# A change to a kernel

A Trainium2 kernel in raw Bass. Each change is traced through the code before it is run; then its result is given, and at the end why.

## The inputs

From the reference program:

~~~python
D_MODEL = 1024
BATCH = 1
SEQ = 1024
DEPTH = 1
DEC_BATCH = 8
DEC_SEQ = 16
PAST_LEN = 1024
CHUNK = 64
D_RNN = 1024
N_LRU_BLOCKS = 16
LRU_BLOCK = D_RNN // N_LRU_BLOCKS
CONV_W = 4
LRU_C = 8.0
SB_HEADS = 4
SB_HEAD_DIM = 128
SB_WIDTH = SB_HEADS * SB_HEAD_DIM
Q_BLOCK = 128
KEY_BLOCK = 128
ML_HEADS = 4
ML_QK_DIM = 64
ML_V_DIM = 128
ML_QK_WIDTH = ML_HEADS * ML_QK_DIM
ML_V_WIDTH = ML_HEADS * ML_V_DIM
N_BRANCH = 3
N_EXPERTS = 32
TOP_K = 4
D_FF = 512
SWIGLU_LIMIT = 7.0
SWIGLU_ALPHA = 1.702
MAX_GROUP_BLOCK = 1024
D_PLE = 256
DN_ALPHA = (2 * DEPTH) ** 0.25
DN_BETA = (8 * DEPTH) ** -0.25
LN_EPS = 1e-5
IN_WIDTHS = (D_RNN, D_RNN, SB_WIDTH, SB_WIDTH, SB_WIDTH, ML_QK_WIDTH, ML_QK_WIDTH,
             ML_V_WIDTH, ML_V_WIDTH, ML_HEADS, ML_HEADS, N_BRANCH * D_MODEL)
N_IN = sum(IN_WIDTHS)
F_GATE_OFF = sum(IN_WIDTHS[:10])
F32 = jnp.float32
kernel_name = 'hybrid_streaming_encoder_step'
~~~

The reference program's inputs, by name, type and shape:

~~~text
x_prompt: float32 [1, 1024, 1024]
x_sample: float32 [8, 16, 1024]
cache_sb_k: float32 [1, 8, 1024, 4, 128]
cache_sb_v: float32 [1, 8, 1024, 4, 128]
state_conv: float32 [1, 8, 3, 1024]
state_lru: float32 [1, 8, 1024]
state_mlstm_c: float32 [1, 8, 4, 64, 128]
state_mlstm_n: float32 [1, 8, 4, 64]
state_mlstm_m: float32 [1, 8, 4]
p_prompt: float32 [1, 1, 1024, 256]
p_sample: float32 [1, 8, 16, 256]
w_in: float32 [1, 1024, 8200]
b_in: float32 [1, 8200]
conv_w: float32 [1, 4, 1024]
conv_b: float32 [1, 1024]
lru_wr: float32 [1, 16, 64, 64]
lru_br: float32 [1, 1024]
lru_wi: float32 [1, 16, 64, 64]
lru_bi: float32 [1, 1024]
lru_lambda: float32 [1, 1024]
ml_norm_g: float32 [1, 512]
w_pa: float32 [1, 1024, 1024]
w_pb: float32 [1, 512, 1024]
w_pc: float32 [1, 512, 1024]
w_out: float32 [1, 1024, 1024]
ln1_g: float32 [1, 1024]
ln1_b: float32 [1, 1024]
router_w: float32 [1, 1024, 32]
router_b: float32 [1, 32]
exp_w1: float32 [1, 32, 1024, 1024]
exp_b1: float32 [1, 32, 1024]
exp_w2: float32 [1, 32, 512, 1024]
exp_b2: float32 [1, 32, 1024]
ple_w: float32 [1, 256, 1024]
ple_gate_w: float32 [1, 1024, 1024]
ple_gate_b: float32 [1, 1024]
ln2_g: float32 [1, 1024]
ln2_b: float32 [1, 1024]
~~~

## The kernel

This version passes the check below. Parts that the changes do not touch are left out, as marked.

~~~python
from contextlib import ExitStack, contextmanager
import numpy as np
import concourse.bass as bass
from concourse import mybir
F32 = mybir.dt.float32
I32 = mybir.dt.int32
U32 = mybir.dt.uint32
F32R = mybir.dt.float32r
ALU = mybir.AluOpType
ACT = mybir.ActivationFunctionType
AX_X = mybir.AxisListType.X
P = 128
# ... lines 13 to 15 left out
NB, LS = 8, 16
TS = NB * LS
T = TP + TS
NT = T // P
# ... lines 20 to 23 left out
H = 4
HD = 128
# ... lines 26 to 40 left out
NSLOT = T * TOPK + NE * SLOTS
# ... lines 42 to 48 left out
    def sem(name):
        owned.append(nc.alloc_semaphore(name))
        return owned[-1]
# ... lines 52 to 56 left out
class WeightStream:
# ... lines 58 to 68 left out
        sem = ctx.enter_context(stage_semaphores(nc))
# ... lines 70 to 83 left out
    def a_high_part(self, act, n):
# ... lines 85 to 87 left out
        self.nc.scalar.copy(self.a_hi[:, (n + 2) % 3], self.a_raw[:, n % 3]).then_inc(self.a_high, 1)
    def a_low_part(self, dve, n):
        dve.wait_ge(self.a_high, n + 1)
        self.nc.vector.tensor_tensor(self.a_lo[:, (n + 2) % 3], self.a_raw[:, n % 3],
                                     self.a_hi[:, (n + 2) % 3].bitcast(F32), ALU.subtract).then_inc(self.a_split, 1)
# ... lines 93 to 102 left out
    def high_part(self, act, q):
# ... lines 104 to 113 left out
        self.nc.scalar.copy(self.hi[:, self.slot(q), :], self.raw[:, (q + 2) % 6, :]).then_inc(self.v_high, 1)
    def low_part(self, dve, q):
        dve.wait_ge(self.v_high, q + 1)
        self.nc.vector.tensor_tensor(self.lo[:, self.slot(q), :], self.raw[:, (q + 2) % 6, :],
                                     self.hi[:, self.slot(q), :].bitcast(F32), ALU.subtract).then_inc(self.v_split, 1)
def stage_front(nc, g, x_hi, x_lo, stream):
    with ExitStack() as ctx:
        sem = ctx.enter_context(stage_semaphores(nc))
        x = ctx.enter_context(nc.sbuf_tensor("x_tokens", [P, NT, D], F32))
        rows = ctx.enter_context(nc.sbuf_tensor("vector_rows", [P, P], F32))
# ... lines 124 to 126 left out
        masks = sem("c_masks")
# ... lines 128 to 167 left out
        def _(pool):
            pool.memset(g.ident[:], 0.0).then_inc(filled, 1)
            pool.wait_ge(filled, 1)
            pool.affine_select(out=g.ident[:], in_=g.ident[:], compare_op=ALU.not_equal, fill=1.0,
                               base=0, pattern=[[-1, P]], channel_multiplier=1).then_inc(ident_ready, 1)
# ... lines 173 to 178 left out
            pool.memset(g.sel[:], 0.0).then_inc(filled, 1)
            pool.wait_ge(filled, len(fills) + 2)
            pool.affine_select(out=g.tri_neg[:], in_=g.tri_neg[:], compare_op=ALU.is_ge, fill=0.0,
                               base=0, pattern=[[-1, P]], channel_multiplier=1)
            pool.affine_select(out=g.tri_before[:], in_=g.tri_before[:], compare_op=ALU.is_ge, fill=0.0,
                               base=-1, pattern=[[1, P]], channel_multiplier=-1)
            pool.affine_select(out=g.strict[:], in_=g.strict[:], compare_op=ALU.is_ge, fill=0.0,
                               base=-1, pattern=[[1, P]], channel_multiplier=-1)
            pool.affine_select(out=g.strict_s[:], in_=g.strict_s[:], compare_op=ALU.is_ge, fill=0.0,
                               base=-1, pattern=[[1, P]], channel_multiplier=-1).then_inc(masks, 1)
            pool.affine_select(out=g.causal[:], in_=g.causal[:], compare_op=ALU.is_ge, fill=NEG,
                               base=0, pattern=[[1, P]], channel_multiplier=-1)
            pool.affine_select(out=g.causal_s[:], in_=g.causal_s[:], compare_op=ALU.is_ge, fill=NEG,
                               base=0, pattern=[[1, P]], channel_multiplier=-1).then_inc(masks, 1)
            pool.affine_select(out=g.sel[:], in_=g.sel[:], compare_op=ALU.not_equal, fill=1.0,
                               base=0, pattern=[[-1, H], [0, P]], channel_multiplier=1)
            pool.wait_ge(masks, 2)
            for tile, fill in ((g.strict_s, 0.0), (g.causal_s, NEG)):
                view = tile[:].rearrange("s (b t) -> s b t", t=LS)
                pool.affine_select(out=view, in_=view, compare_op=ALU.is_ge, fill=fill, base=0,
                                   pattern=[[-LS, NB], [0, LS]], channel_multiplier=1)
        @block.tensor
        def _(pe):
            pe.wait_ge(ident_ready, 1)
            for n, (i, q) in enumerate(units):
# ... lines 204 to 210 left out
                if n == 9:
                    pe.wait_ge(rows_in, 16 * len(loads))
                    nc.tensor.transpose(g.bank[6][:, 0:P], rows[:], g.ident[:]).then_inc(row_turned, 1)
# ... lines 214 to 218 left out
        def _(act):
            for n in range(len(units)):
                act.wait_ge(turned, n + 1)
                nc.scalar.copy(part(x_hi, n), bank(n)).then_inc(high, 1)
# ... lines 223 to 241 left out
def stage_lru(nc, g, x_hi, x_lo, stream):
    order = [("x", 0)] + [piece for m in range(DT) for piece in (("x", m + 1), ("g", m)) if piece[1] < DT]
    at = {piece: n for n, piece in enumerate(order)}
    with ExitStack() as ctx:
        sem = ctx.enter_context(stage_semaphores(nc))
        def sb(name, shape, dt=F32):
# ... lines 248 to 463 left out
        def _(dve):
# ... lines 465 to 528 left out
            nc.vector.tensor_tensor(g.coef[:], g.coef[:], sp_e[:], ALU.subtract).then_inc(lam_sp, 1)
# ... lines 530 to 555 left out
def stage_ml_project(nc, g, x_hi, x_lo, turn, m, stream):
    NBK, R = 6, 3
# ... lines 558 to 560 left out
    with ExitStack() as ctx:
        sem = ctx.enter_context(stage_semaphores(nc))
        def sb(name, shape, dt=F32):
# ... lines 564 to 612 left out
        def parts(row):
# ... lines 614 to 616 left out
        def _(sp):
# ... lines 618 to 633 left out
            sp.dma_start(bias[:].rearrange("p a n -> p (a n)"),
                         g.b_in[0:1, O_MV:O_MV + 1024].broadcast_to([P, 1024])).then_inc(bias_in, 16)
            sp.dma_start(norm_g[:], g.ml_norm_g.broadcast_to([P, 512])).then_inc(norm_in, 16)
# ... lines 637 to 773 left out
        def _(dve):
            count = [0]
            def link(ins):
                count[0] += 1
                ins.then_inc(step, 1)
                dve.wait_ge(step, count[0])
# ... lines 780 to 816 left out
            nc.vector.tensor_tensor(wg_lo[:], w_gates[:].rearrange("p k a c -> p k (a c)"), wg_hi[:].bitcast(F32),
                                    ALU.subtract).then_inc(gates_split, 1)
# ... lines 819 to 849 left out
        def _(act):
# ... lines 851 to 864 left out
            nc.scalar.copy(wg_hi[:], w_gates[:].rearrange("p k a c -> p k (a c)")).then_inc(gates_high, 1)
# ... lines 866 to 903 left out
def stage_sb_project(nc, g, x_hi, x_lo, qT, kT, v_tok, k_new, v_new, stream):
    NBK, B = 6, 3 * DT
    w_hi, w_lo = stream.hi, stream.lo
    with ExitStack() as ctx:
        sem = ctx.enter_context(stage_semaphores(nc))
        def sb(name, shape, dt=F32):
# ... lines 910 to 922 left out
        def _(sp):
            kp, vp = (t[0, 0].rearrange("(i p) h d -> i p (h d)", p=P) for t in (g.o_k_p, g.o_v_p))
            ks, vs = (t[0].rearrange("b t h d -> (b t) (h d)") for t in (g.o_k_s, g.o_v_s))
            sp.dma_start(bias[:].rearrange("p a n -> p (a n)"),
                         g.b_in[0:1, O_SK:O_SK + 1024].broadcast_to([P, 1024])).then_inc(bias_in, 16)
# ... lines 928 to 945 left out
        def _(pe):
            def turn_k(i):
# ... lines 948 to 950 left out
                for h in range(H):
                    last = nc.tensor.transpose(g.bank[6 + i % 2][:, h * P:(h + 1) * P],
                                               k_tok[:, i % 2, h * P:(h + 1) * P], g.ident[:])
# ... lines 954 to 991 left out
        def _(dve):
            def move(n):
# ... lines 994 to 998 left out
                out = (v_tok[:, i, :] if i < NT - 1 else v_new[:]) if s else k_tok[:, i % 2, :]
# ... lines 1000 to 1012 left out
        def _(act):
            def move_kT(i):
                act.wait_ge(k_turned, i + 1)
                nc.scalar.copy(kT[:, :, i * P:(i + 1) * P] if i < NT - 1 else k_new[:],
# ... lines 1017 to 1027 left out
            for c, (lo, hi) in enumerate(CHUNKS3):
                for h in range(H):
                    n = 2 * NT + c * H + h
                    act.wait_ge(prod, n + 1)
                    nc.scalar.activation(qT[:, h, lo:hi], g.bank[n % NBK][:, 0:CHUNK3], ACT.Identity,
                                         bias=g.qbias[:, h:h + 1], scale=SB_SCALE).then_inc(q_moved, 1)
class CacheRing:
    KR, VR = 4, 4
    def __init__(self, nc, ctx, g):
        self.close = ctx.close
        self.units = [(p, half, par) for p in range(NB // 2) for half in (1, 0) for par in range(2)]
        self.kv = [t[0].rearrange("b (j p) h d -> b p j (h d)", p=P) for t in (g.cache_k, g.cache_v)]
        self.kc = ctx.enter_context(nc.sbuf_tensor("cached_k", [P, self.KR, KB // 2, 512], F32, side="right"))
        self.vc = ctx.enter_context(nc.sbuf_tensor("cached_v", [P, self.VR, KB // 2, 512], F32, side="right"))
        sem = ctx.enter_context(stage_semaphores(nc))
# ... lines 1043 to 1045 left out
        p, half, par = self.units[u]
        return self.kv[t][2 * p + par][:, half * (KB // 2):(half + 1) * (KB // 2), :]
    def load_k(self, sp, u):
        sp.dma_start(self.kc[:, u % self.KR], self.source(0, u)).then_inc(self.k_in[u % self.KR], 16)
    def load_v(self, sp, v):
        sp.dma_start(self.vc[:, v % self.VR], self.source(1, v)).then_inc(self.v_in[v % self.VR], 16)
    def load_ahead(self, sp):
        for u in range(self.KR):
# ... lines 1054 to 1060 stand in the diff
    group_of = [[i for i, (m, lo, hi) in enumerate(groups) if m == n] for n in range(N)]
    with ExitStack() as ctx:
        sem = ctx.enter_context(stage_semaphores(nc))
        def sb(name, shape):
            return ctx.enter_context(nc.sbuf_tensor(name, shape, F32))
        stay = sb("p_stick_left", [P, R, TP])
        w = sb("sb_weights", [P, R, TP])
        wT = sb("sb_weightsT", [P, WR, 512])
        z_ready = sem("p_z_ready")
        sig_ready = sem("p_sig_ready")
        masked = sem("p_masked")
        scan_ready = sem("p_scan_ready")
        w_ready = sem("p_w_ready")
        w_turned = sem("p_w_turned")
# ... lines 1075 to 1080 stand in the diff
        @block.sync
        def _(sp):
            cache.load_ahead(sp)
        @block.tensor
        def _(pe):
            def z(n):
                h, qb = units[n]
                keys = (qb + 1) * P
                if n >= 2:
                    pe.wait_ge(sig_ready, n - 1)
                for lo in range(0, keys, 512):
                    hi = min(lo + 512, keys)
                    last = nc.tensor.matmul(z_bank(n)[:, lo:hi], qT[:, h, qb * P:(qb + 1) * P], kT[:, h, lo:hi],
                                            start=True, stop=True)
                last.then_inc(z_ready, 1)
            def turn(n):
                pe.wait_ge(w_ready, n + 1)
                for i in group_of[n]:
# ... lines 1099 to 1101 left out
                    for j in range(lo, hi):
                        last = nc.tensor.transpose(g.bank[4 + i % 2][:, (j - lo) * P:(j - lo + 1) * P],
                                                   w[:, n % R, j * P:(j + 1) * P], g.ident[:])
                    last.then_inc(w_turned, 1)
            def pv(n):
# ... lines 1107 to 1109 left out
                for i in group_of[n]:
                    _, lo, hi = groups[i]
                    pe.wait_ge(w_moved, i + 1)
                    for j in range(lo, hi):
                        last = nc.tensor.matmul(g.bank[6 + n % 2][:, 0:P], v_tok[:, j, h * P:(h + 1) * P],
# ... lines 1115 to 1125 left out
        def _(act):
# ... lines 1127 to 1132 left out
                nc.scalar.activation(w[:, n % R, 0:keys], z_bank(n)[:, 0:keys], ACT.Sigmoid).then_inc(sig_ready, 1)
            def move_w(n):
                for i in group_of[n]:
                    m, lo, hi = groups[i]
                    act.wait_ge(w_turned, i + 1)
                    if i >= WR:
                        act.wait_ge(pv_done, groups[i - WR][0] + 1)
# ... lines 1140 to 1151 stand in the diff
                    part = tile[:, n % R, qb * P:(qb + 1) * P]
                    last = pool.affine_select(out=part, in_=part, compare_op=ALU.is_ge, fill=fill, base=-1,
                                              pattern=[[-1, P]], channel_multiplier=1)
                last.then_inc(masked, 1)
        @block.vector
        def _(dve):
            one = g.ones[:, 0:1]
            def scan(n):
# ... lines 1160 to 1162 left out
                nc.vector.tensor_tensor_scan(part, part, one.broadcast_to([P, keys]), 1.0, ALU.mult, ALU.mult
# ... lines 1164 to 1166 left out
                                        ALU.mult).then_inc(w_ready, 1)
            def move_y(n):
                h, qb = units[n]
                dve.wait_ge(pv_done, n + 1)
                nc.vector.tensor_copy(qT[:, h, qb * P:(qb + 1) * P], g.bank[6 + n % 2][:, 0:P]).then_inc(y_moved, 1)
            for s in range(N + LAG + 1):
                if s >= LAG + 1:
# ... lines 1174 to 1179 stand in the diff
    units = cache.units
    F, U, KR, VR = len(phases), len(units), cache.KR, cache.VR
    HW = HALF * P
    with ExitStack() as ctx:
        sem = ctx.enter_context(stage_semaphores(nc))
        def sb(name, shape):
            return ctx.enter_context(nc.sbuf_tensor(name, shape, F32))
        kc, vc, k_in, v_in = cache.kc, cache.vc, cache.k_in, cache.v_in
# ... lines 1188 to 1225 left out
        def _(sp):
            for s in range(U + 3):
                if KR <= s < U:
                    sp.wait_ge(k_turned, H * (s - KR + 1))
                    cache.load_k(sp, s)
                if s >= 3 + VR:
                    v = s - 3
                    sp.wait_ge(pv_done, (v - VR) // 2 + 1)
                    cache.load_v(sp, v)
        @block.gpsimd
        def _(pool):
# ... lines 1237 to 1239 left out
            for par in range(2):
                last = pool.tensor_copy(qz[:, :, par::2, par * LS:(par + 1) * LS],
                                        qT[:, :, TP:T].rearrange("p h (b t) -> p h b t", t=LS)[:, :, par::2, :])
            last.then_inc(qz_ready, 1)
            pool.affine_select(out=seg[:], in_=seg[:], compare_op=ALU.is_ge, fill=0.0, base=0,
                               pattern=[[-LS, NB]], channel_multiplier=1).then_inc(zeroed, 1)
            pool.wait_ge(zeroed, 3)
            pool.affine_select(out=seg[:], in_=seg[:], compare_op=ALU.is_ge, fill=0.0, base=LS - 1,
                               pattern=[[LS, NB]], channel_multiplier=-1).then_inc(seg_ready, 1)
            pool.memset(y_rows[:], 0.0).then_inc(zeroed, 1)
        @block.tensor
        def _(pe):
            def turn_k(u, h):
# ... lines 1253 to 1257 left out
                for j in range(HALF):
                    last = nc.tensor.transpose(g.bank[4 + h % 2][:, j * P:(j + 1) * P],
                                               kc[:, u % KR, j, h * P:(h + 1) * P], g.ident[:])
# ... lines 1261 to 1273 left out
            def turn_w(f):
# ... lines 1275 to 1282 left out
                for j in range(HALF):
                    c = (half * HALF + j) * P
                    last = nc.tensor.transpose(g.bank[6][:, j * P:(j + 1) * P], w[:, p % 2, c:c + P], g.ident[:])
# ... lines 1286 to 1316 left out
            nc.tensor.transpose(g.bank[6][:, 0:P], g.strict_s[:], g.ident[:]).then_inc(mask_turned, 1)
# ... lines 1318 to 1350 left out
        def move_turned(eng, copy, u, h):
# ... lines 1352 to 1354 left out
            copy(kcT[:, u % 2, h, :], g.bank[4 + h % 2][:]).then_inc(k_moved[h % 2], 1)
        @block.scalar
        def _(act):
# ... lines 1358 to 1365 left out
            def move_w(f):
# ... lines 1367 to 1369 left out
                nc.scalar.copy(wT[:, f % 2].rearrange("p j r -> p (j r)"), g.bank[6][:]).then_inc(w_moved, 1)
            for s in range(U + 6):
# ... lines 1372 to 1380 left out
                if s == 3:
                    act.wait_ge(new_turned, 1)
                    nc.scalar.copy(wnT[:].rearrange("p g r -> p (g r)"), g.bank[6][:]).then_inc(new_moved, 1)
# ... lines 1384 to 1464 left out
def stage_mlstm(nc, g, m, ycT, load_ahead):
    U, S_IN, E_M, G_W = range(4)
    A = HD + 1
    with ExitStack() as ctx:
        sem = ctx.enter_context(stage_semaphores(nc))
# ... lines 1470 to 1483 left out
        num = sb("num", [P, H, A])
        den = sb("den", [P, 3, H])
# ... lines 1486 to 1528 left out
        def _(sp):
            sp.dma_start(n_rows[:], g.state_n[0].rearrange("b (q two) d -> (b q) (two d)", two=2)).then_inc(n_in, 16)
            for n, (first, end) in enumerate(GROUPS):
# ... lines 1532 to 1536 left out
                sp.dma_start(m.kT[:, :, cols], g.mkT_d.rearrange("a p t -> p a t")[:, :, cols]
# ... lines 1538 to 1540 left out
                for i in range(first, end):
                    last = sp.dma_start(m.v_aug[:, i, :, 0:HD], g.mv_d[i].rearrange("p (h e) -> p h e", h=H))
                    last.then_inc(tiles_in[n], 16)
            for two in range(2):
                r = slice(64 * two, 64 * two + 64)
                for pair in range(2):
                    sp.dma_start(cs[r, :, pair, 0:HD], g.state_c[0, :, 2 * pair + two].rearrange("b d e -> d b e")
# ... lines 1548 to 1551 left out
            for two in range(2):
                r = slice(64 * two, 64 * two + 64)
                sp.dma_start(g.o_c_p[0, 0, two::2].rearrange("q d e -> d q e"), c_state[r, :, 0:HD]
                             ).then_inc(states_out, 16)
                sp.dma_start(g.o_n_p[0, 0, two::2].rearrange("q d -> d q"), c_state[r, :, HD],
                             allow_slow_non_contiguous=True).then_inc(states_out, 16)
            for part in range(2):
                b = slice(4 * part, 4 * part + 4)
                sp.wait_ge(c_ready, 8 + 4 * part + 4)
                for two in range(2):
                    r = slice(64 * two, 64 * two + 64)
                    for pair in range(2):
                        sp.dma_start(g.o_c_s[0, b, 2 * pair + two].rearrange("b d e -> d b e"), cs[r, b, pair, 0:HD]
# ... lines 1565 to 1569 left out
        def _(pool):
# ... lines 1571 to 1574 left out
            pool.affine_select(out=seg[:], in_=seg[:], compare_op=ALU.is_ge, fill=0.0, base=0,
                               pattern=[[-LS, NB]], channel_multiplier=1).then_inc(filled, 1)
            pool.wait_ge(filled, 3)
            pool.affine_select(out=seg[:], in_=seg[:], compare_op=ALU.is_ge, fill=0.0, base=LS - 1,
                               pattern=[[LS, NB]], channel_multiplier=-1).then_inc(filled, 1)
            for i in range(NT):
# ... lines 1581 to 1590 left out
                pool.tensor_tensor(kg[:, i % 2].rearrange("p (h d) -> p h d", h=H),
                                   m.k_tok[:, i, :].rearrange("p (h d) -> p h d", h=H),
                                   m.cols[:, G_W, i, :].unsqueeze(2).broadcast_to([P, H, QD]),
                                   ALU.mult).then_inc(kg_ready, 1)
            pool.wait_ge(kg_ready, NT)
            pool.wait_ge(filled, 4)
            for b in range(NB):
                last = pool.tensor_scalar(kgb[:, b], kg[:, (NT - 1) % 2], seg[:, b:b + 1], None, ALU.mult)
            last.then_inc(kg_ready, 1)
        @block.tensor
# ... lines 1601 to 1613 stand in the diff
                if i < 2:
                    pe.wait_ge(blank, 2 + 2 * i)
                if i:
                    pe.wait_ge(wqk_ready, i)
                for h in range(H):
                    last = nc.tensor.matmul(g.bank[1][:, h * P:(h + 1) * P], m.kT[:, h // 2, cols],
                                            m.qz[:, h, cols], start=True, stop=True)
                last.then_inc(s_bank, 1)
            scores(0)
            pe.wait_ge(n_in, 16)
            nc.tensor.transpose(g.bank[5][:, 0:2 * NB], n_rows[:], g.ident[0:2 * NB, 0:2 * NB]).then_inc(n_turned, 1)
# ... lines 1625 to 1682 left out
            nc.tensor.transpose(g.bank[5][0:2 * NB, 0:P], cs[:, :, :, HD].rearrange("p b q -> p (b q)"), g.ident[:]
                                ).then_inc(n_turned, 1)
            for i in range(NT):
# ... lines 1686 to 1688 left out
                for h in range(H):
                    last = nc.tensor.transpose(g.bank[2 + i % 2][:, h * P:(h + 1) * P],
                                               hc[:, i, h * P:(h + 1) * P], g.ident[:])
                last.then_inc(yc_turned, 1)
        @block.scalar
        def _(act):
# ... lines 1695 to 1725 left out
            nc.scalar.copy(n_rows[:], g.bank[5][0:2 * NB, 0:P]).then_inc(n_moved, 1)
# ... lines 1727 to 1729 left out
            for i in range(NT):
# ... lines 1731 to 1733 left out
                nc.scalar.copy(ycT[:, :, i * P:(i + 1) * P],
                               g.bank[2 + i % 2][:].rearrange("p (h t) -> p h t", h=H)).then_inc(yc_moved, 1)
        @block.vector
        def _(dve):
            count = [0]
            def link(ins):
                count[0] += 1
                ins.then_inc(step, 1)
                dve.wait_ge(step, count[0])
# ... lines 1743 to 1752 left out
            nc.vector.memset(m.v_aug[:, :, :, HD:HD + 1], 1.0).then_inc(ones_ready, 1)
            dve.wait_ge(n_turned, 1)
            nc.vector.tensor_copy(cs[:, :, :, HD].rearrange("p b q -> p (b q)"), g.bank[5][:, 0:2 * NB]
# ... lines 1756 to 1763 left out
            def add_inter(i):
                dve.wait_ge(inter_ready, i + 1)
                dve.wait_ge(intra_prod, i + 1)
                for pair in range(2):
                    last = nc.vector.tensor_tensor(num[:, 2 * pair:2 * pair + 2, :].rearrange("p h a -> p (h a)"),
                                                   inter[:, 2 * pair:2 * pair + 2, :].rearrange("p h a -> p (h a)"),
                                                   g.bank[4 + pair][:, 0:2 * A], ALU.add)
# ... lines 1771 to 1778 stand in the diff
                                             den[:, 2].unsqueeze(2).broadcast_to([P, H, HD]), ALU.mult))
                for h in range(H):
                    last = nc.vector.bn_stats(stats[:, i, h, :], hc[:, i, h * P:(h + 1) * P])
                link(last)
                for h in range(H):
                    last = nc.vector.bn_aggr(mv[:, i, h, :], stats[:, i, h, :])
                if i == NT - 1:
# ... lines 1786 to 1812 left out
            def normalize(i):
                for h in range(H):
                    part = hc[:, i, h * P:(h + 1) * P]
                    last = nc.vector.tensor_scalar(part, part, mv[:, i, h, 0:1], rstd[:, i, h, :], ALU.subtract,
# ... lines 1817 to 1827 left out
class MixInputs:
    def __init__(self, nc, ctx, sem, g):
        def sb(name, shape):
            return ctx.enter_context(nc.sbuf_tensor(name, shape, F32))
# ... lines 1832 to 1858 left out
class OutInputs:
    WR = 3
    def __init__(self, nc, ctx, sem, g):
        self.w = ctx.enter_context(nc.sbuf_tensor("w_out_piece", [P, self.WR, 512], F32, side="right"))
# ... lines 1863 to 1868 left out
def stage_mix(nc, g, mixT, yb, yc, early, out_early):
# ... lines 1870 to 1873 left out
    with ExitStack() as ctx:
        sem = ctx.enter_context(stage_semaphores(nc))
        def sb(name, shape, dt=F32):
            return ctx.enter_context(nc.sbuf_tensor(name, shape, dt))
# ... lines 1878 to 1881 left out
        xa, wg, wp, x_in, wg_in, wp_in = early.xa, early.wg, early.wp, early.x_in, early.wg_in, early.wp_in
# ... lines 1883 to 1949 left out
        def _(act):
            def x_high_part(c):
                if c:
                    act.wait_ge(gate_prod, U * c)
                for k in range(DT):
                    if k % 4 == 0:
                        act.wait_ge(x_in[k // 4], 16 * (c + 1))
                    nc.scalar.copy(x_hi[:, k, :], xa[:, k, :]).then_inc(x_high, 1)
            def y_high_part(n):
# ... lines 1959 to 1963 left out
                for k in range(H):
                    nc.scalar.copy(y_hi[:, to + k, :], src[:, first + k, cols]).then_inc(y_high, 1)
            def gate_w_high_part(n):
                act.wait_ge(wg_in[n % 2], 16 * (n // 2 + 1))
                nc.scalar.copy(wg_hi[:, n % 2], wg[:, n % 2]).then_inc(wg_high, 1)
            def proj_w_high_part(n):
                kn = SRC[units[n][1]][1]
                act.wait_ge(wp_in[n % 2], 16 * (n // 2 + 1))
                nc.scalar.copy(wp_hi[:, n % 2, 0:kn, :], wp[:, n % 2, 0:kn, :]).then_inc(wp_high, 1)
# ... lines 1973 to 1993 left out
        def _(dve):
            def x_low_part(c):
                for k in range(DT):
                    dve.wait_ge(x_high, DT * c + k + 1)
                    nc.vector.tensor_tensor(x_lo[:, k, :], xa[:, k, :],
                                            x_hi[:, k, :].bitcast(F32), ALU.subtract).then_inc(x_split, 1)
            def y_low_part(n):
# ... lines 2001 to 2004 left out
                for k in range(H):
                    dve.wait_ge(y_high, done + k + 1)
                    nc.vector.tensor_tensor(y_lo[:, to + k, :], src[:, first + k, cols],
                                            y_hi[:, to + k, :].bitcast(F32), ALU.subtract).then_inc(y_split, 1)
            def gate_w_low_part(n):
                dve.wait_ge(wg_high, n + 1)
                nc.vector.tensor_tensor(wg_lo[:, n % 2], wg[:, n % 2], wg_hi[:, n % 2].bitcast(F32),
                                        ALU.subtract).then_inc(wg_split, 1)
            def proj_w_low_part(n):
                kn = SRC[units[n][1]][1]
                dve.wait_ge(wp_high, n + 1)
                nc.vector.tensor_tensor(wp_lo[:, n % 2, 0:kn, :], wp[:, n % 2, 0:kn, :],
                                        wp_hi[:, n % 2, 0:kn, :].bitcast(F32), ALU.subtract).then_inc(wp_split, 1)
# ... lines 2018 to 2042 left out
def stage_out(nc, g, mixT, x1T, early, load_ahead):
    R, WR = 3, OutInputs.WR
    w, w_in = early.w, early.w_in
    pieces = [(half, k) for half in range(2) for k in range(DT)]
    with ExitStack() as ctx:
        sem = ctx.enter_context(stage_semaphores(nc))
        def sb(name, shape, dt=F32):
# ... lines 2050 to 2083 left out
        def _(sp):
# ... lines 2085 to 2088 left out
            for i in range(NT):
# ... lines 2090 to 2094 left out
                if i == 0:
                    for a, v in enumerate((g.ln1_g, g.ln1_b)):
                        sp.dma_start(norm[:, a, :], v.broadcast_to([P, D])).then_inc(norm_in, 16)
# ... lines 2098 to 2133 left out
        def _(dve):
            def mix_low_part(i):
                dve.wait_ge(m_high, i + 1)
                nc.vector.tensor_tensor(m_lo[:, i % 2], mixT[:, :, i * P:(i + 1) * P], m_hi[:, i % 2].bitcast(F32),
                                        ALU.subtract).then_inc(m_split, 1)
            def w_low_part(n):
# ... lines 2140 to 2142 left out
                nc.vector.tensor_tensor(w_lo[:, k, cols], w[:, n % WR, :], w_hi[:, k, cols].bitcast(F32),
                                        ALU.subtract).then_inc(w_split, 1)
# ... lines 2145 to 2176 left out
        def _(act):
# ... lines 2178 to 2183 left out
            def mix_high_part(i):
                if i >= 2:
                    act.wait_ge(prod, 2 * i - 2)
                nc.scalar.copy(m_hi[:, i % 2], mixT[:, :, i * P:(i + 1) * P]).then_inc(m_high, 1)
            mix_high_part(0)
            for n, (half, k) in enumerate(pieces):
                act.wait_ge(w_in[n % WR], 16 * (n // WR + 1))
                nc.scalar.copy(w_hi[:, k, half * 512:(half + 1) * 512], w[:, n % WR, :]).then_inc(w_high, 1)
# ... lines 2192 to 2222 left out
class RouteInputs:
# ... lines 2224 to 2238 left out
        rows = self.g.p_prompt[0, 0, i * P:(i + 1) * P, :] if i < NT - 1 else self.g.p_sample[0].rearrange(
            "b t d -> (b t) d")
        sp.dma_start(self.p_tok[:, i % 3, :], rows).then_inc(self.p_in[i % 3], 16)
    def load_ahead(self, sp):
        sp.dma_start(self.rw[:], self.g.router_w[0].rearrange("(k p) e -> p k e", p=P)).then_inc(self.rw_in, 16)
        sp.dma_start(self.rb[:], self.g.router_b.broadcast_to([P, NE])).then_inc(self.rw_in, 16)
# ... lines 2245 to 2248 left out
def stage_route(nc, g, x1T, early):
    R = 3
    rw, rb, wr, p_tok, rw_in, w_in, p_in = (early.rw, early.rb, early.wr, early.p_tok, early.rw_in, early.w_in,
                                            early.p_in)
    with ExitStack() as ctx:
        sem = ctx.enter_context(stage_semaphores(nc))
        def sb(name, shape, dt=F32):
# ... lines 2256 to 2272 left out
        before = sb("picked_before_tile", [P, NT + 1, NE])
# ... lines 2274 to 2280 left out
        fill = sb("unused_slots", [P, NSLOT // 64, 2], I32)
# ... lines 2282 to 2351 left out
        def _(sp):
# ... lines 2353 to 2360 left out
            sp.dma_start(bg[:], g.ple_gate_b.broadcast_to([P, D])).then_inc(bg_in, 16)
# ... lines 2362 to 2381 left out
        def _(pool):
# ... lines 2383 to 2386 left out
            pool.memset(fill[:, :, 0], T).then_inc(b2_clear, 1)
            pool.wait_ge(b2_clear, 3)
            pool.memset(fill[:, :, 1], 0).then_inc(ids_ready, 1)
# ... lines 2390 to 2412 left out
        def _(pe):
# ... lines 2414 to 2488 left out
            for a in range(2):
                for r, (lo, rows) in enumerate(SLOT_ROWS):
                    nc.tensor.transpose(g.bank[a][0:rows, r * 64:r * 64 + MAXBLK], table_f[:, a, lo:lo + rows],
                                        g.ident[0:MAXBLK, 0:MAXBLK]).then_inc(table_turned, 1)
        @block.scalar
        def _(act):
            def rows_high(n):
# ... lines 2496 to 2498 left out
                nc.scalar.copy(x_hi[:, n % 2], x1T[:, :, i * P:(i + 1) * P]).then_inc(x_high, 1)
            def weight_high(n):
# ... lines 2501 to 2506 left out
                nc.scalar.copy(w_hi[:, n % PIECES, :], wr[:, n % PIECES, :]).then_inc(w_high, 1)
# ... lines 2508 to 2511 left out
            for c, (lo, hi) in enumerate(CHUNKS3):
                act.wait_ge(logit_sum, c + 1)
                nc.scalar.copy(lgT[:, lo:hi], g.bank[3 + c][0:NE, 0:CHUNK3]).then_inc(logit_moved, 1)
# ... lines 2515 to 2523 left out
            nc.scalar.copy(b2_hi[:], b2_raw[:]).then_inc(b2_high, 1)
            act.wait_ge(b2_clear, 2)
            nc.scalar.copy(b2_p[0:2 * NE, :], b2_raw[0:2 * NE, :]).then_inc(b2_split, 1)
# ... lines 2527 to 2557 left out
        def _(dve):
            count = [0]
            def link(ins):
                count[0] += 1
                ins.then_inc(step, 1)
                dve.wait_ge(step, count[0])
            def rows_low(n):
                i, half = units[n]
                dve.wait_ge(x_high, n + 1)
                nc.vector.tensor_tensor(x_lo[:, n % 2], x1T[:, :, i * P:(i + 1) * P], x_hi[:, n % 2].bitcast(F32),
                                        ALU.subtract).then_inc(x_split, 1)
            def weight_low(n):
                dve.wait_ge(w_high, n + 1)
                nc.vector.tensor_tensor(w_lo[:, n % PIECES, :], wr[:, n % PIECES, :],
                                        w_hi[:, n % PIECES, :].bitcast(F32), ALU.subtract).then_inc(w_split, 1)
# ... lines 2573 to 2593 left out
            def pick():
# ... lines 2595 to 2604 left out
                nc.vector.tensor_tensor(g.gates[:].rearrange("p (i k) -> p i k", k=TOPK), top[:, :, 0:TOPK],
                                        top[:, :, 0:1].broadcast_to([P, NT, TOPK]),
                                        ALU.subtract).then_inc(diff_ready, 1)
# ... lines 2608 to 2627 left out
                nc.vector.tensor_tensor(b2_p[2 * NE:3 * NE, :], b2_raw[2 * NE:3 * NE, :],
                                        b2_hi[2 * NE:3 * NE, :].bitcast(F32), ALU.subtract).then_inc(b2_split, 1)
# ... lines 2630 to 2633 left out
            nblk, upto, base, one = (blocks[:, a, :] for a in range(4))
# ... lines 2635 to 2697 left out
            for c in range(5):
# ... lines 2699 to 2701 left out
                nc.vector.tensor_tensor(pT_lo[:, :, part],
                                        g.bank[6 + c % 2][:].rearrange("p (k t) -> p k t", k=2)[:, :, 0:n * P],
                                        pT_hi[:, :, part].bitcast(F32), ALU.subtract).then_inc(p_moved, 1)
# ... lines 2705 to 2723 left out
def stage_experts(nc, g):
# ... lines 2725 to 2729 left out
    with ExitStack() as ctx:
        sem = ctx.enter_context(stage_semaphores(nc))
        def sb(name, shape, dt=F32):
# ... lines 2733 to 2837 left out
        def _(pool):
# ... lines 2839 to 2854 left out
            def w1_last_low_part(m):
                wait(w1_high, 4 * m + FT)
                pool.tensor_tensor(w1_chunk(w1_lo, FT - 1), w1_chunk(w1, FT - 1),
                                   w1_chunk(w1_hi, FT - 1).bitcast(F32), ALU.subtract).then_inc(w1_last_split, 1)
# ... lines 2859 to 2943 left out
        def _(act):
            def w1_high_part(f, m):
# ... lines 2946 to 2949 left out
                nc.scalar.copy(w1_chunk(w1_hi, f), w1_chunk(w1, f)).then_inc(w1_high, 1)
# ... lines 2951 to 2959 left out
            def step(n, par, ahead):
                n4 = 4 * n
                for f in range(FT):
# ... lines 2963 to 2973 left out
                    nc.scalar.copy(w2_hi[:, f, :], w2[:, f, :]).then_inc(w2_high, 1)
                    act.wait_ge(act_ready, n4 + f + 1)
                    nc.scalar.copy(act_hi[:, f, :], act_t[:, f % 2, :]).then_inc(act_high, 1)
# ... lines 2977 to 2996 left out
        def _(dve):
            def w1_low_part(f, m4):
                dve.wait_ge(w1_high, m4 + f + 1)
                nc.vector.tensor_tensor(w1_chunk(w1_lo, f), w1_chunk(w1, f), w1_chunk(w1_hi, f).bitcast(F32),
                                        ALU.subtract).then_inc(w1_split, 1)
            def rows_low_part(par, m, q):
                dve.wait_ge(t_high, 4 * m + q + 1)
                hi, lo = (xgT[:, par, 2 * q:2 * q + 2, a, :] for a in range(2))
                nc.vector.tensor_tensor(lo, g.bank[q % 2][:].rearrange("p (k s) -> p k s", k=2)[:, :, 0:SLOTS],
                                        hi.bitcast(F32), ALU.subtract).then_inc(t_moved, 1)
# ... lines 3007 to 3011 left out
            def step(n, par, ahead):
# ... lines 3013 to 3020 left out
                for f in range(FT):
# ... lines 3022 to 3035 left out
                    nc.vector.tensor_tensor(w2_lo[:, f, :], w2[:, f, :],
                                            w2_hi[:, f, :].bitcast(F32), ALU.subtract).then_inc(w2_split, 1)
# ... lines 3038 to 3055 left out
def stage_combine(nc, g):
    with ExitStack() as ctx:
        sem = ctx.enter_context(stage_semaphores(nc))
# ... lines 3059 to 3078 left out
        def _(sp):
            for i in range(NT):
                sp.dma_start(res[:, i, :], g.residual_d[i * P:(i + 1) * P, :]).then_inc(res_in[i], 16)
                if i == 0:
                    for a, v in enumerate((g.ln2_g, g.ln2_b)):
                        sp.dma_start(norm[:, a, :], v.broadcast_to([P, D])).then_inc(norm_in, 16)
# ... lines 3085 to 3128 left out
def build_program(nc, i, o):
# ... lines 3130 to 3147 left out
    with ExitStack() as ctx:
        def sb(name, shape, dt=F32):
            return ctx.enter_context(nc.sbuf_tensor(name, shape, dt))
        g.pair = bank_pairs(nc, ctx)
        g.bank = [g.pair[i // 2][:, i % 2, :] for i in range(8)]
        g.ident, g.eps = sb("ident", [P, P]), sb("ln_eps", [P, 1])
# ... lines 3154 to 3158 left out
        with ExitStack() as trunk:
            def tb(name, shape):
                return trunk.enter_context(nc.sbuf_tensor(name, shape, F32))
            g.ones, g.neg_ones, g.tri_neg, g.tri_before = (
                tb(n, [P, P]) for n in ("ones", "neg_ones", "tri_neg", "tri_before"))
            g.strict, g.strict_s, g.causal, g.causal_s = (
                tb(n, [P, P]) for n in ("strict", "strict_s", "causal", "causal_s"))
            g.sel = tb("head_selector", [H, H, P])
# ... lines 3167 to 3172 left out
            with ExitStack() as early:
                m = Shared()
                with ExitStack() as attend:
                    with ExitStack() as split:
                        x_hi = split.enter_context(nc.sbuf_tensor("xT_high", [P, DT, T], F32R, side="right"))
                        x_lo = split.enter_context(nc.sbuf_tensor("xT_low", [P, DT, T], F32R, side="right"))
# ... lines 3179 to 3181 left out
                        m.w = early.enter_context(nc.sbuf_tensor("ml_w_row", [H, T], F32))
                        m.cols = early.enter_context(nc.sbuf_tensor("ml_cols", [P, 4, NT, H], F32))
                        m.s_old = early.enter_context(nc.sbuf_tensor("ml_s_old", [P, H, 16], F32))
                        late = early.enter_context(ExitStack())
                        qT = late.enter_context(nc.sbuf_tensor("qT_then_yb", [P, H, T], F32))
                        stage_ml_project(nc, g, x_hi, x_lo, qT, m, stream)
                        k_new = attend.enter_context(nc.sbuf_tensor("sb_k_new", [P, H, TS], F32))
                        v_new = attend.enter_context(nc.sbuf_tensor("sb_v_new", [P, 512], F32))
                        prompt = attend.enter_context(ExitStack())
# ... lines 3191 to 3198 stand in the diff
                ycT = late.enter_context(nc.sbuf_tensor("ycT", [P, H, T], F32))
                sem = early.enter_context(stage_semaphores(nc))
                mix_early = MixInputs(nc, late, sem, g)
                with ExitStack() as recur:
                    def rb(name, shape):
                        return recur.enter_context(nc.sbuf_tensor(name, shape, F32))
# ... lines 3205 to 3210 stand in the diff
                    stage_mix(nc, g, xT, qT, ycT, mix_early, out_early)
                    late.close()
                    sem = early.enter_context(stage_semaphores(nc))
                    route = RouteInputs(nc, early, sem, g)
                    stage_out(nc, g, xT, xT, out_early, route.load_ahead)
                stage_route(nc, g, xT, route)
        stage_experts(nc, g)
        stage_combine(nc, g)
def kernel(**inputs):
# ... lines 3220 to 3226 left out
    shapes = ((1, TP, D), (NB, LS, D), (1, 1, TP, H, HD), (1, 1, TP, H, HD), (1, 1, CW - 1, D), (1, 1, D),
              (1, 1, H, QD, HD), (1, 1, H, QD), (1, 1, H), (1, NB, LS, H, HD), (1, NB, LS, H, HD),
              (1, NB, CW - 1, D), (1, NB, D), (1, NB, H, QD, HD), (1, NB, H, QD), (1, NB, H))
    nc = bacc.Bacc("TRN2", target_bir_lowering=False, num_devices=1)
    arrays = {f"in_{name}": np.ascontiguousarray(inputs[name]) for name in names}
    ins = [nc.dram_tensor(name, a.shape, mybir.dt.from_np(a.dtype), kind="ExternalInput").ap()
           for name, a in arrays.items()]
    outs = [nc.dram_tensor(f"out_{n}", shape, F32, kind="ExternalOutput").ap() for n, shape in enumerate(shapes)]
# ... lines 3235 to 3237 left out
~~~

## The check

Each version is built for the chip and then run in the instruction-level simulator with its race detector on. The run must end, and the outputs must be finite and agree with the reference within bounds. A version can fail by a data race, a semaphore race, a deadlock, NaN or inf, wrong values, a read of memory that it has not written, or a refusal by the build. The simulator fills memory that was never written with NaN and refuses most reads of bytes that still belong to an earlier tile.

## Change 1, to the kernel above

~~~diff
--- before.py
+++ after.py
@@ -1054,7 +1054,7 @@
             self.load_k(sp, u)
         for v in range(self.VR):
             self.load_v(sp, v)
-def stage_sb_prompt(nc, g, qT, kT, v_tok, cache):
+def stage_sb_prompt(nc, g, qT, kT, v_tok, cache, m):
     units = [(h, qb) for h in range(H) for qb in (4, 3, 5, 2, 6, 1, 7, 0)]
     N, LAG, R, WR = len(units), 3, 4, 4
     groups = [(n, lo, min(lo + 4, qb + 1)) for n, (h, qb) in enumerate(units) for lo in range(0, qb + 1, 4)]
@@ -1075,6 +1075,10 @@
         w_moved = sem("p_w_moved")
         pv_done = sem("p_pv_done")
         y_moved = sem("p_y_moved")
+        rest = ctx.enter_context(nc.sbuf_tensor("ml_w_row_rest", [H, T], F32R))
+        parts_zeroed = sem("p_parts_zeroed")
+        parts_high = sem("p_parts_high")
+        parts_left = sem("p_parts_left")
         block = ctx.enter_context(nc.Block())
         def z_bank(n):
             return g.pair[n % 2][:].rearrange("p a t -> p (a t)")
@@ -1140,12 +1144,29 @@
                     nc.scalar.copy(wT[:, i % WR, 0:(hi - lo) * P], g.bank[4 + i % 2][:, 0:(hi - lo) * P]
                                    ).then_inc(w_moved, 1)
             for s in range(N + LAG):
+                if s == 1:
+                    act.wait_ge(parts_zeroed, 2)
+                    nc.scalar.copy(m.w_parts[0:H], m.w[:]).then_inc(parts_high, 1)
+                if s == 2:
+                    act.wait_ge(parts_left, 1)
+                    nc.scalar.copy(m.w_parts[32:32 + H], m.w[:])
+                    nc.scalar.copy(rest[:], m.w[:]).then_inc(parts_high, 1)
+                    for n, tile in enumerate((g.ident, g.causal, g.causal_s)):
+                        nc.scalar.copy(m.masks[:, n, :], tile[:])
                 if s >= LAG:
                     move_w(s - LAG)
                 if s < N:
                     sigmoids(s)
         @block.gpsimd
         def _(pool):
+            pool.memset(m.w_parts[:].bitcast(F32), 0.0).then_inc(parts_zeroed, 1)
+            pool.memset(m.sel_parts[:].bitcast(F32), 0.0).then_inc(parts_zeroed, 1)
+            pool.wait_ge(parts_zeroed, 2)
+            for part in range(3):
+                rows = m.sel_parts[32 * part:32 * part + 32]
+                pool.affine_select(out=rows, in_=rows.bitcast(F32), compare_op=ALU.not_equal, fill=1.0,
+                                   base=0, pattern=[[-1, H], [0, P]], channel_multiplier=1).then_inc(parts_zeroed, 1)
+                pool.wait_ge(parts_zeroed, 3 + part)
             for n, (h, qb) in enumerate(units):
                 pool.wait_ge(sig_ready, n + 1)
                 for tile, fill in ((stay, 1.0), (w, 0.0)):
@@ -1174,6 +1195,14 @@
                     move_y(s - LAG - 1)
                 if 1 <= s <= N:
                     scan(s - 1)
+                if s == 1:
+                    dve.wait_ge(parts_high, 1)
+                    nc.vector.tensor_tensor(m.w[:], m.w[:], m.w_parts[0:H].bitcast(F32), ALU.subtract
+                                            ).then_inc(parts_left, 1)
+                if s == 2:
+                    dve.wait_ge(parts_high, 2)
+                    dve.wait_ge(parts_left, 1)
+                    nc.vector.tensor_tensor(m.w_parts[64:64 + H], m.w[:], rest[:].bitcast(F32), ALU.subtract)
 def stage_sb_sample(nc, g, qT, k_new, v_new, cache):
     G, HALF = NB // 2, KB // 2
     phases = [(p, half) for p in range(G) for half in (1, 0)]
@@ -1601,13 +1630,13 @@
         def _(pe):
             def scores(i):
                 cols = slice(i * P, (i + 1) * P)
-                mask = g.causal_s if i == NT - 1 else g.causal
                 if i:
                     pe.wait_ge(dexp_ready, i)
-                nc.tensor.matmul(g.bank[0][:], g.ident[:], mask[:].unsqueeze(1).broadcast_to([P, H, P]), start=True,
+                nc.tensor.matmul(g.bank[0][:], m.masks[:, 0, :],
+                                 m.masks[:, 2 if i == NT - 1 else 1, :].unsqueeze(1).broadcast_to([P, H, P]), start=True,
                                  stop=False, skip_group_check=True)
                 for h in range(H):
-                    last = nc.tensor.matmul(g.bank[0][:, h * P:(h + 1) * P], g.sel[:, h, :], m.w[:, cols],
+                    last = nc.tensor.matmul(g.bank[0][:, h * P:(h + 1) * P], m.sel_parts[:, h, :], m.w_parts[:, cols],
                                             start=False, stop=(h == H - 1), skip_group_check=True)
                 last.then_inc(w_bank, 1)
                 tiles_loaded(pe, i)
@@ -1771,8 +1800,8 @@
                 last.then_inc(num_ready, 1)
             def divide(i):
                 dve.wait_ge(num_ready, i + 1)
-                link(nc.vector.tensor_scalar(den[:, 0], num[:, :, HD], -1.0, None, ALU.mult))
-                link(nc.vector.tensor_tensor(den[:, 1], den[:, 0], num[:, :, HD], ALU.max))
+                link(nc.vector.scalar_tensor_tensor(out=den[:, 1], in0=num[:, :, HD], scalar=-1.0, in1=num[:, :, HD],
+                                                    op0=ALU.mult, op1=ALU.max))
                 link(nc.vector.tensor_tensor(den[:, 0], den[:, 1], m.cols[:, E_M, i, :], ALU.max))
                 link(nc.vector.reciprocal(den[:, 2], den[:, 0]))
                 link(nc.vector.tensor_tensor(hc[:, i, :].rearrange("p (h e) -> p h e", h=H), num[:, :, 0:HD],
@@ -3191,8 +3220,13 @@
                         kT = prompt.enter_context(nc.sbuf_tensor("sb_kT", [P, H, TP], F32))
                         v_tok = prompt.enter_context(nc.sbuf_tensor("sb_v", [P, NT - 1, 512], F32))
                         stage_sb_project(nc, g, x_hi, x_lo, qT, kT, v_tok, k_new, v_new, stream)
+                    parts = early.enter_context(ExitStack())
+                    m.w_parts, m.sel_parts = (
+                        parts.enter_context(nc.sbuf_tensor(name, shape, F32R, side="right"))
+                        for name, shape in (("ml_w_row_parts", [96, T]), ("head_selector_parts", [96, H, P])))
+                    m.masks = parts.enter_context(nc.sbuf_tensor("ident_and_masks", [P, 3, P], F32R, side="right"))
                     cache = CacheRing(nc, early.enter_context(ExitStack()), g)
-                    stage_sb_prompt(nc, g, qT, kT, v_tok, cache)
+                    stage_sb_prompt(nc, g, qT, kT, v_tok, cache, m)
                     prompt.close()
                     stage_sb_sample(nc, g, qT, k_new, v_new, cache)
                 cache.close()
@@ -3205,6 +3239,7 @@
                     m.qz, m.kT, m.k_tok = ycT, rb("ml_kT", [P, 2, T]), rb("ml_k", [P, NT, 256])
                     m.v_aug, m.o_gate = rb("ml_v", [P, NT, H, HD + 1]), rb("ml_o", [P, NT, 512])
                     stage_mlstm(nc, g, m, ycT, mix_early.load_ahead)
+                parts.close()
                 xT = early.enter_context(nc.sbuf_tensor("xT", [P, DT, T], F32, side="right"))
                 with ExitStack() as pieces:
                     out_early = OutInputs(nc, pieces, sem, g)
~~~

### Trace

1. The diff in order.
   - `stage_sb_prompt` gains parameter `m`.
   - It adds left-side `rest` [4, 1152] F32R and semaphores `parts_zeroed`, `parts_high`, `parts_left`.
   - ScalarE gains copies at s == 1 and s == 2 into `m.w_parts`, `rest` and `m.masks`.
   - GpSimd gains two memsets and three `affine_select` calls before its unit loop.
   - VectorE gains a subtract into `m.w` at s == 1 and one into `m.w_parts[64:68]` at s == 2.
   - `scores` in `stage_mlstm` takes F32R operands for bank 0.
   - `divide` merges two operations into one `scalar_tensor_tensor`.
   - `build_program` adds right-side `w_parts`, `sel_parts`, `masks` and a later `parts.close()`.

2. Does the new name `m` get shadowed? `group_of` unpacks `(m, lo, hi)` inside a comprehension, whose scope is its own. `m, lo, hi = groups[i]` sits inside `move_w`, so it is local there. The added ScalarE lines stand in `_`, where no printed line assigns `m`. The inner `for n, tile` only shadows a name that the helpers take as a parameter. The names resolve.

3. GpSimd counts. The memset of `w_parts` gives `parts_zeroed` 1 and the memset of `sel_parts` gives 2. After `pool.wait_ge(parts_zeroed, 2)` the part 0 select gives 3 (wait 3), part 1 gives 4 (wait 4) and part 2 gives 5 (wait 5). Can ScalarE's wait for 2 be met by a select's increment instead of a memset's? Every select is issued after 2 has been seen, so 2 always means both memsets.

4. `sel_parts` contents. Each block of 32 rows keeps zero where p - h != 0 and takes 1 where p == h, with the partition counted inside the slice. Rows 0..3, 32..35 and 64..67 therefore hold the head selectors and the other rows hold zeros. The three blocks are disjoint and each follows the memset by a wait. All 96 rows are written.

5. The split chain.
   - ScalarE s=0: `sigmoids(0)`.
   - ScalarE s=1: wait for zeroed 2, copy `m.w` to rows 0..3, `parts_high` = 1.
   - VectorE s=1: `scan(0)`, wait high 1, `m.w -= w_parts[0:H]`, `parts_left` = 1.
   - ScalarE s=2: wait left 1, copy the remainder to rows 32..35 and to `rest`, `parts_high` = 2.
   - VectorE s=2: `scan(1)`, wait high 2 and left 1, write rows 64..67 from `m.w - rest`.
   
   Could VectorE overwrite `m.w` while ScalarE still reads it? High 1 is attached to the very copy that reads it. The same-engine read of `m.w` at s=2 has its own `dve.wait_ge(parts_left, 1)`; the order is needed, because the Trainium skill's VectorE page says its DRAIN does not make a same-engine read-after-write safe, though high 2 already implies left 1.

6. Does that chain cycle with the unit pipeline? `scan(0)` needs `masked` 1, which needs `sig_ready` 1, issued at ScalarE s=0 before any new wait. `scan(1)` needs `sig_ready` 2, issued at ScalarE s=1 after the first copy, which waits only on the memsets. ScalarE s=2 waits for left 1, which needs only `scan(0)` and high 1. PE's `z(2)` needs `sig_ready` 1. At s=3, the first `move_w(0)`, no new wait remains, and none stands at s=18 or the last trip s=34. No cycle appears.

7. Order of the memsets against the writes to rows 64..67. VectorE has no direct `parts_zeroed` wait. High 1 comes from a ScalarE copy issued after `parts_zeroed` 2 was seen, so the memset is ordered through that chain. Rows 32..35 are written on ScalarE itself after the same wait.

8. Writes without increments: rows 32..35, the three `m.masks` copies and rows 64..67. Their first readers are PE matmuls in `stage_mlstm`, two blocks later. No reader inside the prompt block exists. The block end separates them, as it separates `g.sel`, whose select in `stage_front` also carries no increment. Every byte is written: `masks` has slices 0, 1, 2; `w_parts` is [96, 1152], zeroed whole and then filled over the full row width in three groups.

9. Operand legality. Start partitions are 0, 32 and 64. Both subtracts have their two SBUF inputs at partition 0, so the quadrant hazard does not arise. All new writes are to SBUF. GpSimd touches no PSUM. The contraction is over 96 rows with M = 128 and N = 128; the mask matmul has N = 512 fp32, exactly one bank. Both operands of each altered matmul are F32R. The memsets write through an F32 view, and zero is the same value in either type; the selects and copies write as F32R. Whether the builder objects to that view is not shown, and nothing printed contradicts it.

10. Values in bank 0. The mask matmul with `start=True` clears and sets all 512 columns, then each head adds in its own 128 columns with `start=False`. The selector ones pick high + middle + low of `w`, each part being the remainder of the previous rounding: `rest` is the same rounding of the same `m.w` as rows 32..35. So the sum restores `w` to about fp32. Rounding NEG only shifts a masking constant. Is the old `m.w` still needed, now that it holds a remainder? The printed reader in `scores` has moved to `w_parts`; lines 1625 to 1682 and 1743 to 1752 are left out, and no printed line reads it later.

11. `divide`. Before: den1 = max(-num, num) through den0. Now (num * -1.0) max num goes directly to den1, so the same |num|. The following write to `den[:, 0]` follows a `link`, which counts itself, so one fewer step shifts no constant. Both inputs are the same SBUF column.

12. Space. New right-side bytes: `w_parts` 4608, `sel_parts` 4·128·4 = 2048, `masks` 3·128·4 = 1536, total 8192. The cache is 2·4·4·512·4 = 65536, so the right side reaches 73728, equal to `xT_high` + `xT_low` (2·8·1152·4 = 73728). On the left `rest` adds 4608. Printed left tensors in the prompt stage come to roughly 113 KB with `rest`, so the printed sum is near 187 KB of about 212,800 bytes. The sample and mlstm totals cannot be formed from printed lines; each grows by 8192.

13. Lifetimes. `parts` opens before the cache and lies beneath it on the right. `cache.close()` comes first, `parts.close()` follows `stage_mlstm`, and `xT` opens on the right only afterwards. `MixInputs` and `recur` use the left side. The `load_ahead` transfers in flight at the block ends target the cache or the left side, not the freed bytes.

14. Weighing. No printed access is unordered and no wait lacks its increment. The riskiest new access is the in-place overwrite of `m.w` on VectorE against ScalarE's reads, closed by `dve.wait_ge(parts_high, 1)` before it and `act.wait_ge(parts_left, 1)` after it. What remains open is space in the left-out stages and any unseen reader of `m.w`. The forecast is a pass.

Verdict before the run: it passes the check (chance of passing: 80 in 100).

### Result

The version passed the check. It also gave the right result on a Trainium2 chip.

## Why change 1 passed

A near version failed with a data race:

~~~text
RaceCondition: Serialization hazard (Pool instruction with Q7 core 0 reading SBUF partitions 32-47 then Pool instruction with Q7 core 2 reading SBUF partitions 32-47): the earlier instruction is Pool instruction #52 and engine Pool is only synchronized with Pool instructions through #50 when the current instruction issues; two Q7 cores both reading, or both writing, the same 16 SBUF partitions at the same time can corrupt data and hang the Pool engine (seen on trn2 hardware). Make the Pool engine wait for the earlier instruction's completion before it issues the current one.
Earlier instruction:
[cut]
~~~

From that version to this one:

~~~diff
--- before.py
+++ after.py
@@ -1166,5 +1166,6 @@
                 rows = m.sel_parts[32 * part:32 * part + 32]
                 pool.affine_select(out=rows, in_=rows.bitcast(F32), compare_op=ALU.not_equal, fill=1.0,
-                                   base=0, pattern=[[-1, H], [0, P]], channel_multiplier=1)
+                                   base=0, pattern=[[-1, H], [0, P]], channel_multiplier=1).then_inc(parts_zeroed, 1)
+                pool.wait_ge(parts_zeroed, 3 + part)
             for n, (h, qb) in enumerate(units):
                 pool.wait_ge(sig_ready, n + 1)
~~~

The riskiest spot is the hand-over from the `sel_parts` selects to the unit loop on the Pool queue. `rows = m.sel_parts[32 * part:32 * part + 32]` starts at partition 32 for part 1. Q7 cores count from the operand's start, so core 0 takes partitions 32 to 47. The unit loop's `pool.affine_select(out=part, in_=part, ...)` works on `stay` and `w` from partition 0, where core 2 takes partitions 32 to 47. The tensors differ, yet two cores read the same 16 partitions. `pool.wait_ge(sig_ready, n + 1)` does not help: ScalarE's sigmoid waits on no select.

The near version lacked the increment and wait on each select. Its message has Pool synchronized only through #50, likely the second memset, covered by `pool.wait_ge(parts_zeroed, 2)`. Then #52 is likely the part 1 select, and the current instruction likely the loop's first select.

Here `.then_inc(parts_zeroed, 1)` with `pool.wait_ge(parts_zeroed, 3 + part)` waits for 3, 4 and 5, so all three selects are complete before the loop. The deciding rule is the message's. The Trainium skill's GPSIMD page agrees that consecutive Pool instructions are no barrier between cores, though it states only the stale-read case.

The trace in hindsight. The forecast was right. Step 3 decided it in part: it recounted `parts_zeroed` correctly through 5, but tested only whether a wrong increment could meet a wait. It never asked what waits 3 to 5 prevent, and no step compared the start-32 and start-64 selects with the start-0 selects of the unit loop. Step 14 named the `m.w` overwrite as riskiest; that access is properly closed, but the near run failed elsewhere. The pass settles the doubts of steps 9 and 12 about the F32 view in the build and about space, and shows no harm from an unseen reader of `m.w` in step 10. Step 13's claim about in-flight `load_ahead` transfers rested partly on left-out lines.

To carry over. When a change adds Pool instructions on operands starting at partition 32 or 64 beside ones starting at 0, map each Q7 core to its partitions by start and check that a completion wait separates any two instructions where different cores reach the same 16 partitions, even in different tensors.
